# A change to a kernel

A Trainium2 kernel in raw Bass. Each change is traced through the code before it is run; then its result is given, and at the end why.

## The inputs

From the reference program:

~~~python
D_MODEL = 2048
BATCH = 1
SEQ = 256
DEPTH = 2
HEAD_DIM = 64
ATTN_WIDTH = D_MODEL // 2
N_Q_HEADS = ATTN_WIDTH // HEAD_DIM
N_KV_HEADS = N_Q_HEADS // 4
Q_PER_KV = N_Q_HEADS // N_KV_HEADS
KV_WIDTH = N_KV_HEADS * HEAD_DIM
WINDOW = 128
ATTN_BLOCK = 128
SSM_WIDTH = D_MODEL - ATTN_WIDTH
SSM_HEAD_DIM = 64
SSM_HEADS = SSM_WIDTH // SSM_HEAD_DIM
SSM_GROUPS = 4
HEADS_PER_GROUP = SSM_HEADS // SSM_GROUPS
D_STATE = 128
CONV_WIDTH = 4
CHUNK = 128
CONV_CH = SSM_WIDTH + 2 * SSM_GROUPS * D_STATE
MIX_WIDTH = ATTN_WIDTH + SSM_WIDTH
SPLIT_SIZES = (ATTN_WIDTH, KV_WIDTH, KV_WIDTH, SSM_WIDTH, CONV_CH, SSM_HEADS)
IN_PROJ_WIDTH = sum(SPLIT_SIZES)
SPLIT_POINTS = tuple(int(s) for s in np.cumsum(SPLIT_SIZES)[:-1])
D_FF = ((8 * D_MODEL // 3 + 255) // 256) * 256
EPS = 1e-6
DT_MIN = 0.001
DT_MAX = 0.1
kernel_name = 'hybrid_swa_sink_mamba2_parallel_heads'
_drawn_inputs = setup_inputs
def setup_inputs(seed: int = 0) -> dict:
    key = jax.random.key(seed)
    ks = jax.random.split(key, 20)
    f32 = jnp.float32
    def nrm(k, shape, scale):
        return jax.random.normal(k, shape, f32) * scale
    log_dt = jax.random.uniform(ks[9], (DEPTH, SSM_HEADS), f32,
                                float(np.log(DT_MIN)), float(np.log(DT_MAX)))
    dt0 = jnp.exp(log_dt)
    dt_bias = dt0 + jnp.log(-jnp.expm1(-dt0))
    return {
        'x': nrm(ks[0], (BATCH, SEQ, D_MODEL), 1.0),
        'attn_norm_w': 1.0 + nrm(ks[1], (DEPTH, D_MODEL), 0.02),
        'w_in': nrm(ks[2], (DEPTH, D_MODEL, IN_PROJ_WIDTH), D_MODEL ** -0.5),
        'q_norm_w': 1.0 + nrm(ks[3], (DEPTH, HEAD_DIM), 0.02),
        'k_norm_w': 1.0 + nrm(ks[4], (DEPTH, HEAD_DIM), 0.02),
        'sinks': nrm(ks[5], (DEPTH, N_Q_HEADS), 0.5),
        'conv_w': nrm(ks[6], (DEPTH, CONV_WIDTH, CONV_CH), CONV_WIDTH ** -0.5),
        'conv_b': nrm(ks[7], (DEPTH, CONV_CH), 0.02),
        'dt_bias': dt_bias,
        'a_log': jnp.log(jax.random.uniform(ks[8], (DEPTH, SSM_HEADS), f32, 1.0, 16.0)),
        'd_skip': 1.0 + nrm(ks[10], (DEPTH, SSM_HEADS), 0.1),
        'ssm_norm_w': 1.0 + nrm(ks[11], (DEPTH, SSM_WIDTH), 0.02),
        'w_out': nrm(ks[12], (DEPTH, MIX_WIDTH, D_MODEL), MIX_WIDTH ** -0.5),
        'ffn_norm_w': 1.0 + nrm(ks[13], (DEPTH, D_MODEL), 0.02),
        'w_gate': nrm(ks[14], (DEPTH, D_MODEL, D_FF), D_MODEL ** -0.5),
        'w_up': nrm(ks[15], (DEPTH, D_MODEL, D_FF), D_MODEL ** -0.5),
        'w_down': nrm(ks[16], (DEPTH, D_FF, D_MODEL), D_FF ** -0.5),
    }
def setup_inputs(seed=0):
    import zlib
    import numpy as np
    out = dict(_drawn_inputs(seed))
    spreads = {}
    factors = {'q_norm_w': 8.0,
     'k_norm_w': 8.0,
     'sinks': 87.978,
     'ssm_norm_w': 3.326,
     'ffn_norm_w': 3.181}
    for name, (base, spread) in spreads.items():
        noise = np.random.default_rng([zlib.crc32(name.encode()), seed]).standard_normal(out[name].shape)
        drawn = base * np.exp(spread * noise) if base else spread * noise
        out[name] = __import__('jax').numpy.asarray(drawn.astype(out[name].dtype))
    for name, factor in factors.items():
        out[name] = (out[name] * factor).astype(out[name].dtype)
    return out
~~~

## The kernel

This version passes the check below. Parts that the changes do not touch are left out, as marked.

~~~python
import math
from contextlib import ExitStack
import concourse.bass as bass
from concourse import mybir
ALU = mybir.AluOpType
ACT = mybir.ActivationFunctionType
F32 = mybir.dt.float32
F32R = mybir.dt.float32r
BF16 = mybir.dt.bfloat16
AX_X = mybir.AxisListType.X
P = 128
N = 512
HEAD = 64
Q_PER_KV = 4
# ... lines 15 to 20 left out
B_, C_ = 2, 3
def hybrid_decoder(nc, x, attn_norm_w, w_in, q_norm_w, k_norm_w, sinks, conv_w, conv_b, dt_bias, a_log,
                   d_skip, ssm_norm_w, w_out, ffn_norm_w, w_gate, w_up, w_down, out):
    DEPTH, D, _ = w_in.shape
    T = x.shape[1] // P
    TOK = T * P
    KT = D // P
    HQ = sinks.shape[1]
    HKV = HQ // Q_PER_KV
    HS = dt_bias.shape[1]
    GROUPS = 4
# ... lines 32 to 36 left out
    CT = N // P
# ... lines 38 to 48 left out
    FT = FF // P
# ... lines 50 to 59 left out
    def in_bank(layer, g):
        return bank_of(layer, g)
# ... lines 62 to 75 left out
    with ctx:
        def sb(name, shape, dt=F32, align=32):
            return ctx.enter_context(nc.sbuf_tensor(name, shape, dt, align_bytes=align))
        def sem(name):
            return ctx.enter_context(nc.semaphore(name))
        ps = ctx.enter_context(nc.psum_tensor("ps", [P, 8, N], F32))
# ... lines 82 to 87 left out
        w_lo = sb("w_lo", [P, RING, 2, N], F32R, 512)
        sb("w_lo_gap", [P, P])
        at_w, w_size = 33280, RING * 2 * N * 4 + P * 4
        w_hi_s = nc.alloc_sbuf_tensor_at("w_hi_s", [P, RING, 2, N], F32R, offset=at_w + 64)
        w_lo_s = nc.alloc_sbuf_tensor_at("w_lo_s", [P, RING, 2, N], F32R, offset=at_w + w_size + 64)
# ... lines 93 to 95 left out
        h_hi = sb("h_hi", [P, KT, TOK], F32R, 128)
        h_lo = sb("h_lo", [P, KT, TOK], F32R, 128)
        stage = sb("stage", [P, 2, T, N])
# ... lines 99 to 103 left out
        MEANS = [D, HEAD, GW]
# ... lines 105 to 125 left out
        rsb = sb("rsb", [P, TOK])
        ea = sb("ea", [P, HS])
        cums = sb("cums", [P, 3, HS])
        crest = sb("crest", [P, T, HS])
        PIECE = 32
        cpart = sb("cpart", [P, T, 4, PIECE], BF16)
        pick = sb("pick", [P, HS], BF16)
# ... lines 133 to 141 stand in the diff
        at_lo = at_hi + FT * TILE
        m_hi = f_hi = nc.alloc_sbuf_tensor_at("f_hi", [P, FT, TOK], F32R, offset=at_hi)
        m_lo = f_lo = nc.alloc_sbuf_tensor_at("f_lo", [P, FT, TOK], F32R, offset=at_lo)
        sp = nc.alloc_sbuf_tensor_at("sp", [P, 6, T, HS], F32, offset=at_lo + FT * TILE)
# ... lines 146 to 148 left out
        def under(name, shape):
            size = 4 * math.prod(shape[1:])
            for at, end in free.items():
                if at + size <= end:
                    placed[name] = at
                    del free[at]
                    free[at + size] = end
                    return nc.alloc_sbuf_tensor_at(name, shape, F32, offset=at)
            raise ValueError(name)
        acc = under("acc", [P, CT, TOK])
        bt = under("bt", [P, GROUPS, TOK])
        ctm = under("ctm", [P, GROUPS, TOK])
        ys = under("ys", [P, T, HS * HEAD])
        kT = under("kT", [P, HKV, TOK])
        qT = under("qT", [P, HQ // 2, TOK])
        sc = under("sc", [P, 2, 2, 3 * P])
        decay = under("decay", [P, 2, HPG, P])
        pT = under("pT", [P, 2, 3 * P])
# ... lines 167 to 173 stand in the diff
        cumT = nc.alloc_sbuf_tensor_at("cumT", [P, TOK], BF16, offset=placed["dtT"])
        raw_landed = [sem(f"raw_landed{i}") for i in range(RING)]
        hi_split = sem("hi_split")
        lo_split = sem("lo_split")
        pair_used = sem("pair_used")
        act_evac = sem("act_evac")
        mixed_added, down_added = sem("mixed_added"), sem("down_added")
        x_landed = [sem(f"x_landed{n}") for n in range(4)]
        rows_landed = sem("rows_landed")
        params_landed = sem("params_landed")
        set_up, ident_ready, const_ready = sem("set_up"), sem("ident_ready"), sem("const_ready")
        vec_psum, vec_ready = sem("vec_psum"), sem("vec_ready")
        xT_psum, h_hi_ready, h_lo_ready = sem("xT_psum"), sem("h_hi_ready"), sem("h_lo_ready")
        x_squares, x_sums, rs_ready = sem("x_squares"), sem("x_sums"), sem("rs_ready")
        wdt_hi_ready, wdt_lo_ready, dt_psum = sem("wdt_hi_ready"), sem("wdt_lo_ready"), sem("dt_psum")
        dtT_ready, dt_turned = sem("dtT_ready"), sem("dt_turned")
        cpart_ready, cumT_psum, cumT_ready = sem("cpart_ready"), sem("cumT_psum"), sem("cumT_ready")
        dt_abs, dt_exp, dta_ready = sem("dt_abs"), sem("dt_exp"), sem("dta_ready")
        cum_psum, cum_ready, ecum_ready = sem("cum_psum"), sem("cum_ready"), sem("ecum_ready")
        ch_psum, conv_ready, silu_ready = sem("ch_psum"), sem("conv_ready"), sem("silu_ready")
        tok_psum, tok_ready = sem("tok_psum"), sem("tok_ready")
        seg_psum, decay_ready, mt_ready = sem("seg_psum"), sem("decay_ready"), sem("mt_ready")
        xdt_ready, y_psum, state_ready, y_ready = sem("xdt_ready"), sem("y_psum"), sem("state_ready"), sem("y_ready")
# ... lines 197 to 204 stand in the diff
        gate_scaled, gate_silu, ff_ready = sem("gate_scaled"), sem("gate_silu"), sem("ff_ready")
        ff_hi, ff_lo = sem("ff_hi"), sem("ff_lo")
        stored = sem("stored")
        dve_step, pool_step, act_step = sem("dve_step"), sem("pool_step"), sem("act_step")
# ... lines 209 to 211 left out
            def done(self, ins):
                self.n += 1
                ins.then_inc(self.s, 1)
                self.eng.wait_ge(self.s, self.n)
        def load_x(eng, n):
            cols = slice(n * N, (n + 1) * N)
# ... lines 218 to 220 left out
        def _(sp):
# ... lines 222 to 226 left out
            def load_rows(layer):
# ... lines 228 to 235 left out
                for at, src in ((V_Q, q_norm_w), (V_K, k_norm_w)):
                    sp.dma_start(vrows[at:at + 1, :].rearrange("o (w d) -> o w d", w=2),
                                 src[one, :].unsqueeze(1).broadcast_to([1, 2, HEAD])).then_inc(rows_landed, 16)
            def store(n):
                sp.wait_ge(down_added, (DEPTH - 1) * DCH + n + 1)
                sp.dma_start(out[0, :, n * N:(n + 1) * N].rearrange("(t p) d -> p t d", p=P),
                             xr[:, :, n * N:(n + 1) * N]).then_inc(stored, 16)
            def source(layer, p):
# ... lines 244 to 246 left out
                elif p < P_FF:
                    w, r, col = w_out, OUT_ROWS[p % PPG], (p - P_OUT) // PPG * N
# ... lines 249 to 251 left out
                else:
                    n, q = (p - P_DOWN) // DOWN, (p - P_DOWN) % DOWN
                    w, r, col = w_down, 2 * q, n * N
                return w[one, r * P:(r + 2) * P, col:col + N]
# ... lines 256 to 267 left out
        def _(pool):
            own = Steps(pool, pool_step)
            def once(ins, n=[0]):
                n[0] += 1
                ins.then_inc(set_up, 1)
                pool.wait_ge(set_up, n[0])
            for s, credit in ((lo_split, RING), (pair_used, RING)):
                pool.memset(numbers[:, 5:6], 0.0).then_inc(s, credit)
                once(pool.memset(numbers[:, 6:7], 0.0))
            once(pool.memset(ident[:, :], 0.0))
            once(pool.affine_select(out=ident[:, :], in_=ident[:, :], compare_op=ALU.not_equal, fill=1.0, base=0,
                                    pattern=[[-1, P]], channel_multiplier=1))
            pool.memset(numbers[:, 7:8], 0.0).then_inc(ident_ready, 1)
            once(pool.memset(tri[:, :], 1.0))
            once(pool.affine_select(out=tri[:, :], in_=tri[:, :], compare_op=ALU.is_ge, fill=0.0, base=0,
                                    pattern=[[1, P]], channel_multiplier=-1))
            once(pool.tensor_copy(identb[:, :], ident[:, :]))
            load_x(pool, 1)
            once(pool.memset(maskb[:, :, :], 0.0))
            once(pool.affine_select(out=maskb[:, :, :], in_=maskb[:, :, :], compare_op=ALU.is_ge, fill=NEG, base=0,
                                    pattern=[[0, HPG], [1, P]], channel_multiplier=-1))
            once(pool.iota(dist[:, 0:P], pattern=[[1, P]], base=0, channel_multiplier=-1,
                           allow_small_or_imprecise_dtypes=True))
            once(pool.iota(dist[:, P:3 * P], pattern=[[1, 2 * P]], base=-P, channel_multiplier=-1,
                           allow_small_or_imprecise_dtypes=True))
            once(pool.affine_select(out=dist[:, 0:P], in_=dist[:, 0:P], compare_op=ALU.is_ge, fill=NEG, base=0,
                                    pattern=[[-1, P]], channel_multiplier=1))
            once(pool.affine_select(out=dist[:, P:3 * P], in_=dist[:, P:3 * P], compare_op=ALU.is_ge, fill=NEG,
                                    base=P, pattern=[[-1, 2 * P]], channel_multiplier=1))
            once(pool.affine_select(out=dist[:, P:3 * P], in_=dist[:, P:3 * P], compare_op=ALU.is_gt, fill=NEG,
# ... lines 298 to 304 stand in the diff
            once(pool.tensor_tensor(pick[:, :], crest[:, 0, :], ident[:, 2 * PIECE:2 * PIECE + HS], ALU.add))
            once(pool.memset(wdt_s[:, KT * 2 * HS:].bitcast(F32), 0.0))
            load_x(pool, 3)
            pool.memset(numbers[:, 7:8], 0.0).then_inc(const_ready, 1)
            for layer in range(DEPTH):
                one = slice(layer, layer + 1)
                for dst, src in ((dtb, dt_bias), (alog, a_log), (dskip, d_skip), (sink, sinks)):
                    pool.dma_start(dst[:, :], src[one, :].partition_broadcast(P)).then_inc(params_landed, 16)
                pool.dma_start(wdt[:, :, :], w_in[one, :, DT_COL:DT_COL + HS].rearrange("o (k p) n -> p (o k) n", p=P)) \
                    .then_inc(params_landed, 16)
                def power(out_, v, total, n, done):
                    def const(i):
                        c = numbers[:, i:i + 1]
                        return c.broadcast_to([P, v.shape[1]]) if len(v.shape) == 2 else \
                            c.unsqueeze(2).broadcast_to([P, v.shape[1], v.shape[2]])
                    own.done(pool.tensor_tensor(v, total, const(MEANS.index(n)), ALU.mult))
                    own.done(pool.tensor_tensor(v, v, const(3), ALU.add))
# ... lines 322 to 324 left out
                def norm_qk(k):
                    st = stage[:, k % 2]
                    heads = HKV if k == 0 else 8
                    pool.wait_ge(qk_sums, layer * 3 + k + 1)
                    power(rq[:, :, 0:heads], rqv[:, :, 0:heads], ssq[:, :, 0:heads], HEAD,
                          lambda i: own.done(i))
                    for t in range(T):
                        scale = rq[:, t, 0:heads].unsqueeze(2).broadcast_to([P, heads, HEAD])
                        src = st[:, t, 0:heads * HEAD].rearrange("p (h d) -> p h d", d=HEAD)
                        if k == 0:
                            for twice in range(2):
                                dst = acc[:, 2 * t:2 * t + 2, :].rearrange("p a (j w d) -> p (a j) w d", w=2, d=HEAD)
                                last = pool.tensor_tensor(dst[:, :, twice, :], src, scale, ALU.mult)
                        else:
                            last = pool.tensor_tensor(src, src, scale, ALU.mult)
                    last.then_inc(qk_scaled, 1)
                def scan_inputs(u):
# ... lines 342 to 344 left out
                    def spread(v):
                        return v.unsqueeze(2).broadcast_to([P, HPG, HEAD])
                    def heads(v):
                        return v.rearrange("p (h d) -> p h d", d=HEAD)
# ... lines 349 to 356 left out
                    pool.tensor_tensor(heads(xdt[:, b, :]), x_in, spread(dt[:, c, hs]), ALU.mult).then_inc(xdt_ready, 1)
                    if c == 0:
                        pool.tensor_tensor(heads(xde[:, :]), x_in, spread(dte[:, hs]), ALU.mult).then_inc(xdt_ready, 1)
                    pool.tensor_tensor(heads(dx[:, b, :]), x_in, spread(dskip[:, hs]), ALU.mult).then_inc(xdt_ready, 1)
# ... lines 361 to 386 left out
        def _(pe):
# ... lines 388 to 397 left out
            def turned(bank, tiles, s, parts=1):
                for i, (at, src) in enumerate(tiles):
                    done = nc.tensor.transpose(ps[0:src.shape[1], bank + at // N, at % N:at % N + src.shape[0]],
                                               src, ident[0:src.shape[0], 0:src.shape[0]])
                    if (i + 1) % (len(tiles) // parts) == 0:
                        done.then_inc(s, 1)
# ... lines 404 to 422 left out
            def conv_out(layer, j):
                pe.wait_ge(silu_ready, layer * 4 + (j + 1))
                if j == B_:
                    tiles = [(g * P, bt[:, g, 0:P]) for g in range(GROUPS)]
                else:
                    tiles = [(t * N + m * P, acc[:, m, t * P:(t + 1) * P]) for t in range(T) for m in range(CT)]
# ... lines 429 to 439 left out
            def cumulate(layer):
# ... lines 441 to 444 left out
                nc.tensor.matmul(ps[:, 6, 2 * HS:3 * HS], tri[:, P - 1:P].broadcast_to([P, P]), dta_[:, 0, :], start=True, stop=True) \
# ... lines 446 to 453 left out
            def scan_a(layer, u):
# ... lines 455 to 464 left out
                for k in range(HPG):
                    h = g * HPG + k
                    nc.tensor.matmul(ps[:, 6, k * P:(k + 1) * P], pick[:, h:h + 1].broadcast_to([P, P]),
# ... lines 468 to 471 left out
            def scan_b(layer, u):
# ... lines 473 to 475 left out
                for k in range(HPG):
                    nc.tensor.matmul(ps[:, 7, 2 * P + k * HEAD:2 * P + (k + 1) * HEAD], decay[:, u % 2, k, :],
                                     xdt[:, u % 2, k * HEAD:(k + 1) * HEAD], start=True, stop=True)
# ... lines 479 to 482 left out
                else:
                    pe.wait_ge(state_ready, layer * 4 + (g + 1))
                    last = nc.tensor.matmul(ps[:, 6, 0:GW], ctm[:, g, P:2 * P], state[:, :], start=True, stop=True)
                last.then_inc(y_psum, 1)
# ... lines 487 to 511 stand in the diff
                    last = nc.tensor.matmul(ps[:, 6 + half, P:3 * P], qT[rows, a, P:2 * P], kT[rows, j, :],
# ... lines 513 to 550 stand in the diff
                for k in range(2):
                    for m in range(CT):
                        for h, w in ((h_hi, w_hi_s), (h_lo, w_hi_s), (h_hi, w_lo_s)):
                            done = nc.tensor.matmul(ps[:, bank + m // 2, m % 2 * TOK:(m % 2 + 1) * TOK],
                                                    w[:, slot, k, m * P:(m + 1) * P], h[:, rows + k, :],
# ... lines 556 to 558 left out
            def spread_rs(layer):
                pe.wait_ge(rs_ready, layer * 2 + 2)
                for t in range(T):
                    last = nc.tensor.transpose(ps[:, 6, t * P:(t + 1) * P], rs[:, t:t + 1].broadcast_to([P, P]),
                                               ident[:, :])
                last.then_inc(rsb_psum, 1)
            def turn_vecs(layer):
                pe.wait_ge(rows_landed, layer * 112 + 112)
                turned(6, [(0, vrows[:, :])], vec_psum)
# ... lines 568 to 570 left out
            for layer in range(DEPTH):
# ... lines 572 to 577 left out
                for g in range(G_IN):
                    if g >= 2:
                        pe.wait_ge(act_evac, layer * G_IN + (g - 1))
                    elif layer:
# ... lines 582 to 584 left out
                    for q in range(PPG):
# ... lines 586 to 588 left out
                        products(q % RING, base + p, 2 * q, in_bank(layer, g), h_hi, h_lo, q == 0, q == PPG - 1)
# ... lines 590 to 598 left out
                            cumulate(layer)
                        if p == 19:
                            turn_cum(layer)
                        if 8 <= p < 40 and p % 8 == 0:
# ... lines 603 to 620 stand in the diff
                    else:
                        pe.wait_ge(mixed_added, layer * DCH + (n - 1))
                    for q, r in enumerate(OUT_ROWS):
                        p = P_OUT + n * PPG + q
                        if n == 0 and r < 8:
                            pe.wait_ge(ma_lo, layer * 8 + (r + 2))
                        if n == 0 and r >= 8:
# ... lines 628 to 640 stand in the diff
                            if n == 1:
                                pe.wait_ge(mg_lo, layer * 4 + 4)
                                pe.wait_ge(ma_lo, layer * 8 + 8)
                            turn_x(layer, 1, n - 1)
# ... lines 645 to 665 left out
                for n in range(DCH):
                    if n == 0:
                        pe.wait_ge(gate_scaled, layer * FCH + FCH)
                    elif n == 1:
# ... lines 670 to 684 left out
        def _(act):
            own = Steps(act, act_step)
            def split(pair):
# ... lines 688 to 691 left out
                nc.scalar.copy(split_buffers(pair % PAIRS)[0][:, slot, :, :], raw[:, slot, :, :]).then_inc(hi_split, 1)
            def turned_hi(dst, row, bank, vec, turned_, first, s):
                for b in range(2):
                    act.wait_ge(turned_, first + b)
                    for k in range(2):
                        m = 2 * b + k
                        last = nc.scalar.activation(dst[:, row + m, :], ps[:, bank + b, k * TOK:(k + 1) * TOK],
                                                    ACT.Copy, scale=vecs[:, vec + m:vec + m + 1])
# ... lines 700 to 703 left out
            def squares(layer, out_, src, total, last=False):
                ins = nc.scalar.activation(out_, src, ACT.Square, accum_out=total)
                if last:
                    ins.then_inc(x_squares, 1)
                else:
                    own.done(ins)
            def x_square(layer, i):
                t, half = i // 2, i % 2
                for n in (2 * half, 2 * half + 1):
                    act.wait_ge(x_landed[n], 16)
                squares(layer, stage[:, 0].rearrange("p t n -> p (t n)"), xr[:, t, half * 2 * N:(half + 1) * 2 * N],
                        ssx[:, t, half:half + 1], i == 3)
            def x_chunk_squares(layer, norm, n):
# ... lines 717 to 720 left out
                for t in range(T):
                    squares(layer, stage[:, 0, t, :], xr[:, t, n * N:(n + 1) * N], ssx[:, t, n:n + 1],
                            n == DCH - 1 and t == T - 1)
            def evacuate(layer, g):
# ... lines 725 to 731 left out
                if g in (7, 8):
                    act.wait_ge(qkT_psum, layer * 3 + (g - 5))
                width = HKV * HEAD if g == 4 else N
                for t in range(T):
# ... lines 736 to 742 stand in the diff
                    for t in range(T):
                        v = ps[:, in_bank(layer, g) + t, 0:width]
                        last = nc.scalar.activation(v, v, ACT.Square, scale=rs[:, t:t + 1])
                    last.then_inc(qk_squares, 1)
            def silu(layer, j):
                act.wait_ge(conv_ready, layer * 4 + (j + 1))
                dst = bt if j == B_ else ctm if j == C_ else acc
                nc.scalar.activation(dst[:, :, :], acc[:, :, :], ACT.Silu).then_inc(silu_ready, 1)
            def to_tokens(layer, j):
                act.wait_ge(tok_psum, layer * 3 + (j + 1))
                if j == B_:
                    last = nc.scalar.copy(btok[:, :, :], ps[:, 4, :].rearrange("p (g s) -> p g s", g=GROUPS))
                else:
                    for t in range(T):
                        last = nc.scalar.copy(ys[:, t, j * N:(j + 1) * N], ps[:, 4 + t, :])
                last.then_inc(tok_ready, 1)
            def scale_qk(layer, k):
# ... lines 760 to 766 stand in the diff
                g, c = u // 2, u % 2
                act.wait_ge(seg_psum, layer * 8 + (u + 1))
                for k in range(HPG):
                    h = g * HPG + k
                    last = nc.scalar.activation(decay[:, u % 2, k, :], ps[:, 6, k * P:(k + 1) * P], ACT.Exp,
                                                bias=ncum[:, c, h:h + 1])
                last.then_inc(decay_ready, 1)
            def exps(layer, a):
                act.wait_ge(sc_ready, layer * 8 + (a + 1))
# ... lines 776 to 789 stand in the diff
                    for g in range(2):
                        ins = nc.scalar.activation(stage[:, 1 - z, t, g * GW:(g + 1) * GW],
                                                   ys[:, t, z * N + g * GW:z * N + (g + 1) * GW], ACT.Square,
                                                   accum_out=ssg[:, z, t, g:g + 1])
                ins.then_inc(g_squares, 1)
            def g_hi(layer, z):
                turned_hi(m_hi, 8 + CT * z, 4, V_SSM + CT * z, gT_psum, layer * 4 + (2 * z + 1), mg_hi)
            def rsb_out(layer):
                act.wait_ge(rsb_psum, layer + 1)
                nc.scalar.copy(rsb[:, :], ps[:, 6, 0:TOK]).then_inc(rsb_ready, 1)
# ... lines 800 to 803 left out
            def ff_high(layer, c):
                act.wait_ge(ff_ready, layer * FCH + c + 1)
                nc.scalar.copy(f_hi[:, CT * c:CT * (c + 1), :],
# ... lines 807 to 811 left out
            own.done(nc.scalar.copy(vecs[:, :], ps[:, 6, 0:VROWS]))
            nc.scalar.mul(qw[:, :], vecs[:, V_Q:V_Q + 1], HEAD ** -0.5).then_inc(vec_ready, 1)
# ... lines 814 to 817 left out
            for layer in range(DEPTH):
                base = layer * PAIRS
                for p in range(PAIRS):
# ... lines 821 to 829 left out
                    if p == 6:
                        act.wait_ge(params_landed, layer * 80 + 80)
                        nc.scalar.copy(wdt_parts[:, :, 0, :], wdt[:, :, :]).then_inc(wdt_hi_ready, 1)
                    if p % 8 == 7 and p < 63:
                        evacuate(layer, p // 8)
                    if p == 12:
                        act.wait_ge(dt_abs, layer + 1)
                        nc.scalar.activation(sp[:, 1, :, :], sp[:, 0, :, :], ACT.Exp, scale=-1.0)
                        nc.scalar.activation(ea[:, :], alog[:, :], ACT.Exp).then_inc(dt_exp, 1)
                    if p == 20:
                        act.wait_ge(cumT_psum, layer + 1)
                        nc.scalar.copy(cumT[:, :], ps[:, 7, 0:TOK]).then_inc(cumT_ready, 1)
                    if p == 19:
                        act.wait_ge(cum_ready, layer + 1)
                        nc.scalar.activation(ecum[:, :], cums[:, 1, :], ACT.Exp)
                        nc.scalar.activation(dte[:, :], togo[:, :], ACT.Exp).then_inc(ecum_ready, 1)
                    if 13 <= p < 38 and p % 8 == 5:
# ... lines 847 to 853 stand in the diff
                        if p % 2 == 0:
                            decays(layer, u)
                        elif u % 2 == 0:
                            act.wait_ge(y_psum, layer * 8 + (u + 1))
# ... lines 858 to 875 stand in the diff
                        x_chunk_squares(layer, 1, (p - 82) // 8)
                    if P_FF <= p < P_DOWN:
                        c, q = (p - P_FF) // PER_FF, (p - P_FF) % PER_FF
                        if c == 0 and q == PPG:
# ... lines 880 to 886 left out
                    if layer + 1 < DEPTH and p == P_DOWN + 1:
                        act.wait_ge(vec_psum, layer + 2)
                        own.done(nc.scalar.copy(vecs[:, :], ps[:, 6, 0:VROWS]))
                        nc.scalar.mul(qw[:, :], vecs[:, V_Q:V_Q + 1], HEAD ** -0.5).then_inc(vec_ready, 1)
# ... lines 891 to 897 left out
        def _(dve):
            own = Steps(dve, dve_step)
            v_ = nc.vector
            def split_lo(pair):
# ... lines 902 to 904 left out
                v_.tensor_tensor(lo[:, slot, :, :], raw[:, slot, :, :], hi[:, slot, :, :].bitcast(F32),
                                 ALU.subtract).then_inc(lo_split, 1)
            def turned_lo(dst, hi, row, bank, vec, hi_ready, first, s):
                for b in range(2):
                    dve.wait_ge(hi_ready, first + b)
                    for k in range(2):
                        m = 2 * b + k
                        last = v_.scalar_tensor_tensor(dst[:, row + m, :], ps[:, bank + b, k * TOK:(k + 1) * TOK],
                                                       vecs[:, vec + m:vec + m + 1], hi[:, row + m, :].bitcast(F32),
                                                       ALU.mult, ALU.subtract)
# ... lines 915 to 918 left out
            def x_sum(layer, norm, n):
                dve.wait_ge(x_squares, layer * 2 + (norm + 1))
                v_.tensor_reduce(xsum[:, :], ssx[:, :, 0:n], AX_X, ALU.add).then_inc(x_sums, 1)
# ... lines 922 to 925 left out
            def dt_out(layer):
                dve.wait_ge(const_ready, 1)
                dve.wait_ge(dt_psum, layer + 1)
                v_.tensor_copy(dtT[:, :], ps[:, 6, 0:TOK]).then_inc(dtT_ready, 1)
# ... lines 930 to 959 left out
            def cum_out(layer):
# ... lines 961 to 963 left out
                v_.tensor_tensor(togo[:, :], cums[:, 2, :], cums[:, 0, :], ALU.subtract).then_inc(cum_ready, 1)
# ... lines 965 to 969 left out
            def conv(layer, j, m):
# ... lines 971 to 978 left out
                for s in range(1, CONV_W):
                    ins = v_.scalar_tensor_tensor(acc[:, m, s:TOK], u[:, 0:TOK - s], tap(CONV_W - 1 - s),
# ... lines 981 to 983 left out
                    else:
                        own.done(ins)
            def qk_sum(layer, k):
# ... lines 987 to 989 left out
                heads = HKV if k == 0 else 8
                for t in range(T):
                    last = v_.tensor_reduce(ssq[:, t, 0:heads], ps[:, in_bank(layer, 4 + k) + t, 0:heads * HEAD]
                                            .rearrange("p (h d) -> p h d", d=HEAD), AX_X, ALU.add)
                last.then_inc(qk_sums, 1)
            def mask_cb(layer, u):
                dve.wait_ge(decay_ready, layer * 8 + (u + 1))
                d = decay[:, u % 2, :, :]
                v_.tensor_tensor(d, d, ps[:, 7, 0:P].unsqueeze(1).broadcast_to([P, HPG, P]), ALU.mult) \
                    .then_inc(mt_ready, 1)
            def y_out(layer, u):
# ... lines 1001 to 1004 left out
                if c == 0:
                    v_.tensor_tensor(y, within, d, ALU.add).then_inc(y_ready, 1)
                else:
                    own.done(v_.tensor_tensor(d, within, d, ALU.add))
                    own.done(v_.tensor_tensor(
                        y.rearrange("p (h d) -> p h d", d=HEAD), ps[:, 6, 0:GW].rearrange("p (h d) -> p h d", d=HEAD),
                        ecum[:, g * HPG:(g + 1) * HPG].unsqueeze(2).broadcast_to([P, HPG, HEAD]), ALU.mult))
                    v_.tensor_tensor(y, y, d, ALU.add).then_inc(y_ready, 1)
            def score(layer, a):
                dve.wait_ge(sc_psum, layer * 8 + (a + 1))
                if a:
                    dve.wait_ge(p_ready, layer * 8 + a)
                for half in range(2):
                    last = v_.scalar_tensor_tensor(sc[:, a % 2, half, :], dist[:, :], SLOPES[2 * a + half],
                                                   ps[:, 6 + half, 0:3 * P], ALU.mult, ALU.add)
                own.done(last)
                for t in range(T):
                    last = v_.tensor_reduce(mx[:, 0, :, t], sc[:, a % 2, :, t * P:(2 * t + 1) * P], AX_X, ALU.max)
                own.done(last)
                snk = sink[:, 2 * a:2 * a + 2].unsqueeze(2).broadcast_to([P, 2, T])
                own.done(v_.tensor_tensor(mx[:, 1, :, :], mx[:, 0, :, :], snk, ALU.max))
                v_.tensor_scalar(mx[:, 2, :, :], mx[:, 1, :, :], -1.0, None, ALU.mult)
                v_.tensor_tensor(mx[:, 3, :, :], snk, mx[:, 1, :, :], ALU.subtract).then_inc(sc_ready, 1)
            def p_out(layer, a):
# ... lines 1029 to 1046 stand in the diff
            def add_mixed(layer, n):
                dve.wait_ge(pair_used, layer * PAIRS + (P_OUT + (n + 1) * PPG + RING))
                for t in range(T):
                    v = xr[:, t, n * N:(n + 1) * N]
                    last = v_.tensor_tensor(v, v, ps[:, out_bank(layer, n) + t, :], ALU.add)
                last.then_inc(mixed_added, 1)
            def add_down(layer, n):
                dve.wait_ge(pair_used, layer * PAIRS + (P_DOWN + (n + 1) * DOWN + RING))
                for t in range(T):
                    v = xr[:, t, n * N:(n + 1) * N]
                    last = v_.scalar_tensor_tensor(v, ps[:, down_bank(layer, n) + t, :], rs[:, t:t + 1], v,
                                                   ALU.mult, ALU.add)
# ... lines 1059 to 1061 left out
            def scale_gate(layer, c):
# ... lines 1063 to 1066 left out
                v_.tensor_tensor(by_tile(stage[:, 0]), by_tile(ps[:, at:at + 2, :]),
                                 rsb[:, :].unsqueeze(1).broadcast_to([P, CT, TOK]), ALU.mult).then_inc(gate_scaled, 1)
            def form_ff(layer, c):
# ... lines 1070 to 1072 left out
                v_.tensor_tensor(stage[:, 1], ps[:, at:at + 2, :], stage[:, 0], ALU.mult).then_inc(ff_ready, 1)
            def ff_low(layer, c):
                dve.wait_ge(ff_hi, layer * FCH + c + 1)
                tiles = slice(CT * c, CT * (c + 1))
                v_.tensor_tensor(f_lo[:, tiles, :], by_tile(stage[:, 1]), f_hi[:, tiles, :].bitcast(F32),
                                 ALU.subtract).then_inc(ff_lo, 1)
            split_lo(0)
            x_lo(0, 0, 0)
            split_lo(1)
            x_lo(0, 0, 1)
            split_lo(2)
# ... lines 1084 to 1092 stand in the diff
                        x_lo(layer, 0, 2 + p // 2)
                    if layer and p == 1:
                        x_lo(layer, 0, 3)
                    if p == 6:
# ... lines 1097 to 1107 left out
                        cum_out(layer)
                    if p in (40, 48, 56):
                        qk_sum(layer, (p - 40) // 8)
                    if 40 <= p < 56:
# ... lines 1112 to 1127 stand in the diff
                        x_lo(layer, 1, (p - 81) // 8)
                    if p == 106:
                        x_sum(layer, 1, DCH)
                    if P_FF <= p < P_DOWN:
# ... lines 1132 to 1164 left out
~~~

## The check

Each version is built for the chip and then run in the instruction-level simulator with its race detector on. The run must end, and the outputs must be finite and agree with the reference within bounds. A version can fail by a data race, a semaphore race, a deadlock, NaN or inf, wrong values, a read of memory that it has not written, or a refusal by the build. The simulator fills memory that was never written with NaN and refuses most reads of bytes that still belong to an earlier tile.

## Change 1, to the kernel above

~~~diff
--- before.py
+++ after.py
@@ -133,9 +133,10 @@
         togo = sb("togo", [P, HS])
         ecum = sb("ecum", [P, HS])
         dte = sb("dte", [P, HS])
-        vaug = sb("vaug", [P, T, HKV, HEAD + 1])
+        vtok = sb("vtok", [P, T, HKV, HEAD])
         mx = sb("mx", [P, 4, 2, T])
         es = sb("es", [P, 2, 2, T])
+        p_total = sb("p_total", [P, 2, 2, T])
         den = sb("den", [P, 2, 2, T])
         TILE = TOK * 4
         at_hi = (229344 - 2 * FT * TILE) // 1024 * 1024
@@ -167,7 +168,6 @@
         btok = under("btok", [P, GROUPS, P])
         xdt = under("xdt", [P, 2, GW])
         dx = under("dx", [P, 2, GW])
-        ao = under("ao", [P, 2, T, P])
         xde = under("xde", [P, GW])
         state = under("state", [P, GW])
         dtT = under("dtT", [P, TOK])
@@ -197,8 +197,8 @@
         qk_squares, qk_sums, qk_scaled = sem("qk_squares"), sem("qk_sums"), sem("qk_scaled")
         qkT_psum, qkT_ready = sem("qkT_psum"), sem("qkT_ready")
         sc_psum, sc_ready, p_ready, pT_psum = sem("sc_psum"), sem("sc_ready"), sem("p_ready"), sem("pT_psum")
-        pT_act, pT_dve, pv_psum, ao_ready = sem("pT_act"), sem("pT_dve"), sem("pv_psum"), sem("ao_ready")
-        aoT_psum, ma_hi, ma_lo = sem("aoT_psum"), sem("ma_hi"), sem("ma_lo")
+        p_scaled, pT_act, pT_dve = sem("p_scaled"), sem("pT_act"), sem("pT_dve")
+        pv_psum, ma_hi, ma_lo = sem("pv_psum"), sem("ma_hi"), sem("ma_lo")
         gated, g_squares, g_normed = sem("gated"), sem("g_squares"), sem("g_normed")
         gT_psum, mg_hi, mg_lo = sem("gT_psum"), sem("mg_hi"), sem("mg_lo")
         rsb_psum, rsb_ready = sem("rsb_psum"), sem("rsb_ready")
@@ -298,7 +298,6 @@
                                     base=0, pattern=[[1, 2 * P]], channel_multiplier=-1))
             for i, value in enumerate([1.0 / n for n in MEANS] + [EPS, -0.5]):
                 once(pool.memset(numbers[:, i:i + 1], value))
-            once(pool.memset(vaug[:, :, :, HEAD:HEAD + 1], 1.0))
             load_x(pool, 2)
             once(pool.memset(cpart[:, :, :, :], 0.0))
             once(pool.tensor_tensor(crest[:, 0, :], ident[:, 0:HS], ident[:, PIECE:PIECE + HS], ALU.add))
@@ -487,25 +486,20 @@
             def turn_qk(layer, k):
                 pe.wait_ge(qk_scaled, layer * 3 + (k + 1))
                 if k == 2:
-                    pe.wait_ge(pT_act, layer * 8 + 1)
-                    pe.wait_ge(pT_dve, layer * 8 + 1)
+                    pe.wait_ge(sc_ready, layer * 8 + 2)
                 elif k == 1:
                     pe.wait_ge(qkT_ready, layer * 3 + 1)
                 if k == 0:
                     tiles = chunk_tiles(lambda t: acc[:, 2 * t:2 * t + 2, :].rearrange("p a c -> p (a c)"))
                 else:
                     tiles = chunk_tiles(lambda t: stage[:, k % 2, t, :])
-                turned(4, tiles, qkT_psum)
+                turned(6 if k == 2 else 4, tiles, qkT_psum)
             def scores(layer, a):
-                pe.wait_ge(qkT_ready, layer * 3 + (2 if a < 4 else 3))
+                pe.wait_ge(qkT_ready, layer * 3 + (2 if a < 2 else 3))
                 if a == 0:
                     pe.wait_ge(y_ready, layer * 8 + 8)
-                if a == 1:
-                    pe.wait_ge(sc_ready, layer * 8 + 1)
-                if a >= 2:
-                    pe.wait_ge(ao_ready, layer * 8 + (a - 1))
-                if a >= 3:
-                    pe.wait_ge(ma_lo, layer * 8 + (a - 2))
+                else:
+                    pe.wait_ge(sc_ready, layer * 8 + a)
                 for half in range(2):
                     rows, j = slice(half * HEAD, (half + 1) * HEAD), 2 * a // Q_PER_KV
                     nc.tensor.matmul(ps[:, 6 + half, 0:P], qT[rows, a, 0:P], kT[rows, j, 0:P], start=True, stop=True)
@@ -513,38 +507,29 @@
                                             start=True, stop=True)
                 last.then_inc(sc_psum, 1)
             def turn_p(layer, a):
-                pe.wait_ge(p_ready, layer * 8 + (a + 1))
-                if a == 1:
-                    pe.wait_ge(qkT_ready, layer * 3 + 3)
-                if a:
-                    pe.wait_ge(pT_act, layer * 8 + a)
-                    pe.wait_ge(pT_dve, layer * 8 + a)
+                pe.wait_ge(p_scaled, layer * 8 + (a + 1))
+                if a == 7:
+                    pe.wait_ge(mg_lo, layer * 4 + 2)
+                elif a:
+                    pe.wait_ge(ma_lo, layer * 8 + a)
                 turned(4, [(half * N + i * P, sc[:, a % 2, half, i * P:(i + 1) * P])
                            for half in range(2) for i in range(3)], pT_psum)
             def weigh_v(layer, a):
                 pe.wait_ge(pT_act, layer * 8 + (a + 1))
                 pe.wait_ge(pT_dve, layer * 8 + (a + 1))
-                if a < 7:
-                    pe.wait_ge(sc_ready, layer * 8 + (a + 2))
-                else:
-                    pe.wait_ge(ao_ready, layer * 8 + 7)
-                w = HEAD + 1
                 j = 2 * a // Q_PER_KV
-                for half in range(2):
-                    o = [ps[:, 6, (half * T + t) * w:(half * T + t + 1) * w] for t in range(T)]
-                    nc.tensor.matmul(o[0], pT[:, half, 0:P], vaug[:, 0, j, :], start=True, stop=True)
-                    nc.tensor.matmul(o[1], pT[:, half, P:2 * P], vaug[:, 0, j, :], start=True, stop=False)
-                    last = nc.tensor.matmul(o[1], pT[:, half, 2 * P:3 * P], vaug[:, 1, j, :], start=False, stop=True)
+                for keys in range(T):
+                    for half in range(2):
+                        last = nc.tensor.matmul(ps[half * HEAD:(half + 1) * HEAD, 4, keys * P:TOK], vtok[:, keys, j, :],
+                                                pT[:, half, keys * TOK:TOK + keys * P], start=(keys == 0),
+                                                stop=(keys == T - 1))
                 last.then_inc(pv_psum, 1)
-            def turn_ao(layer, a):
-                pe.wait_ge(ao_ready, layer * 8 + (a + 1))
-                if a >= 6:
-                    pe.wait_ge(ma_lo, layer * 8 + a)
-                turned(7, [(t * P, ao[:, a % 2, t, :]) for t in range(T)], aoT_psum)
             def turn_g(layer, z):
                 pe.wait_ge(g_normed, layer * 4 + 2 * (z + 1))
-                if z:
-                    pe.wait_ge(mg_lo, layer * 4 + 2)
+                if z == 0:
+                    pe.wait_ge(ma_lo, layer * 8 + 7)
+                else:
+                    pe.wait_ge(ma_lo, layer * 8 + 8)
                 turned(4, chunk_tiles(lambda t: ys[:, t, z * N:(z + 1) * N]), gT_psum, 2)
             def products_turned(slot, pair, rows, bank, first, last):
                 pe.wait_ge(lo_split, pair + (1 + RING))
@@ -603,18 +588,18 @@
                             conv_in(layer, p // 8 - 1)
                         if 14 <= p < 38 and p % 8 == 6:
                             conv_out(layer, p // 8 - 1)
-                        if p in (43, 51, 59):
+                        if p in (43, 51):
                             turn_qk(layer, (p - 43) // 8)
                         if 40 <= p < 56:
                             (scan_a, scan_b)[p % 2](layer, (p - 40) // 2)
-                        if 59 <= p and p % 2:
-                            weigh_v(layer, (p - 59) // 2)
-                        if 61 <= p and p % 2:
-                            turn_ao(layer, (p - 61) // 2)
                         if 56 <= p and p % 2 == 0:
                             scores(layer, (p - 56) // 2)
-                        if 58 <= p and p % 2 == 0:
-                            turn_p(layer, (p - 58) // 2)
+                        if 59 <= p and p % 2:
+                            turn_p(layer, (p - 59) // 2)
+                        if 60 <= p and p % 2 == 0:
+                            weigh_v(layer, (p - 60) // 2)
+                        if p == 59:
+                            turn_qk(layer, 2)
                 for n in range(DCH):
                     if n < 2:
                         pe.wait_ge(act_evac, layer * G_IN + (G_IN - 1 + n))
@@ -628,13 +613,12 @@
                             pe.wait_ge(mg_lo, layer * 4 + (r // 2 - 3))
                         products(q % RING, base + p, r, out_bank(layer, n), m_hi, m_lo, q == 0, q == PPG - 1)
                         if p == 72:
+                            weigh_v(layer, 6)
+                            turn_g(layer, 0)
+                        if p == 73:
                             turn_p(layer, 7)
-                        if p == 73:
+                        if p == 74:
                             weigh_v(layer, 7)
-                            turn_ao(layer, 6)
-                            turn_g(layer, 0)
-                        if p == 74:
-                            turn_ao(layer, 7)
                         if p == 76:
                             turn_g(layer, 1)
                         if n and q == 1:
@@ -736,7 +720,7 @@
                     last = nc.scalar.activation(stage[:, g % 2, t, 0:width], ps[:, in_bank(layer, g) + t, 0:width],
                                                 ACT.Silu if g >= 7 else ACT.Copy, scale=rs[:, t:t + 1])
                     if g == 4:
-                        last = nc.scalar.activation(vaug[:, t, :, 0:HEAD], ps[:, in_bank(layer, g) + t, width:N]
+                        last = nc.scalar.activation(vtok[:, t, :, :], ps[:, in_bank(layer, g) + t, width:N]
                                                     .rearrange("p (h d) -> p h d", d=HEAD), ACT.Copy, scale=rs[:, t:t + 1])
                 last.then_inc(act_evac, 1)
                 if 4 <= g < 7:
@@ -760,7 +744,7 @@
                 act.wait_ge(qkT_psum, layer * 3 + (k + 1))
                 for b in range(2):
                     dst = kT[:, 2 * b:2 * b + 2, :] if k == 0 else qT[:, 4 * (k - 1) + 2 * b:4 * (k - 1) + 2 * b + 2, :]
-                    last = nc.scalar.activation(dst, ps[:, 4 + b, :].rearrange("p (a c) -> p a c", a=2), ACT.Copy,
+                    last = nc.scalar.activation(dst, ps[:, (6 if k == 2 else 4) + b, :].rearrange("p (a c) -> p a c", a=2), ACT.Copy,
                                                 scale=vecs[:, V_K:V_K + 1] if k == 0 else qw[:, :])
                 last.then_inc(qkT_ready, 1)
             def decays(layer, u):
@@ -776,14 +760,15 @@
                 for half in range(2):
                     for t in range(T):
                         v = sc[:, a % 2, half, t * P:(2 * t + 1) * P]
-                        nc.scalar.activation(v, v, ACT.Exp, bias=mx[:, 2, half, t:t + 1])
+                        nc.scalar.activation(v, v, ACT.Exp, bias=mx[:, 2, half, t:t + 1],
+                                             accum_out=p_total[:, a % 2, half, t:t + 1])
                 nc.scalar.activation(es[:, a % 2, :, :], mx[:, 3, :, :], ACT.Exp).then_inc(p_ready, 1)
             def p_out(layer, a):
                 act.wait_ge(pT_psum, layer * 8 + (a + 1))
                 nc.scalar.copy(pT[:, 0, :], ps[:, 4, 0:3 * P]).then_inc(pT_act, 1)
             def ao_hi(layer, a):
-                act.wait_ge(aoT_psum, layer * 8 + (a + 1))
-                nc.scalar.copy(m_hi[:, a, :], ps[:, 7, 0:TOK]).then_inc(ma_hi, 1)
+                act.wait_ge(pv_psum, layer * 8 + (a + 1))
+                nc.scalar.copy(m_hi[:, a, :], ps[:, 4, 0:TOK]).then_inc(ma_hi, 1)
             def gate_squares(layer, z):
                 act.wait_ge(gated, layer * 2 + (z + 1))
                 for t in range(T):
@@ -847,7 +832,7 @@
                         silu(layer, p // 8 - 1)
                     if 14 <= p < 38 and p % 8 == 6 and p // 8 - 1 < 3:
                         to_tokens(layer, p // 8 - 1)
-                    if p in (43, 51, 59):
+                    if p in (43, 51):
                         scale_qk(layer, (p - 43) // 8)
                     if 40 <= p < 56:
                         u = (p - 40) // 2
@@ -858,18 +843,18 @@
                             nc.scalar.copy(state[:, :], ps[:, 6, 0:GW]).then_inc(state_ready, 1)
                     if 57 <= p < 73 and p % 2:
                         exps(layer, (p - 57) // 2)
-                    if 58 <= p < 74 and p % 2 == 0:
-                        p_out(layer, (p - 58) // 2)
-                    if 61 <= p < 75 and p % 2:
-                        ao_hi(layer, (p - 61) // 2)
+                    if 59 <= p < 75 and p % 2:
+                        p_out(layer, (p - 59) // 2)
+                    if p == 59:
+                        scale_qk(layer, 2)
+                    if 60 <= p < 76 and p % 2 == 0:
+                        ao_hi(layer, (p - 60) // 2)
                     if p in (63, 71):
                         evacuate(layer, p // 8)
-                    if p == 74:
-                        ao_hi(layer, 7)
+                    if p in (72, 76):
+                        g_hi(layer, (p - 72) // 4)
                     if p in (64, 72):
                         gate_squares(layer, (p - 64) // 8)
-                    if p in (73, 76):
-                        g_hi(layer, (p - 73) // 3)
                     if p in (81, 89, 97, 105):
                         x_hi(layer, 1, (p - 81) // 8)
                     if p in (82, 90, 98, 106):
@@ -1029,18 +1014,16 @@
                 dve.wait_ge(pT_psum, layer * 8 + (a + 1))
                 v_.tensor_copy(pT[:, 1, :], ps[:, 5, 0:3 * P]).then_inc(pT_dve, 1)
             def normalise(layer, a):
-                dve.wait_ge(pv_psum, layer * 8 + (a + 1))
-                if a >= 2:
-                    dve.wait_ge(aoT_psum, layer * 8 + (a - 1))
-                pv = ps[:, 6, 0:2 * T * (HEAD + 1)].rearrange("p (h t e) -> p h t e", h=2, t=T)
-                own.done(v_.tensor_tensor(den[:, 0, :, :], pv[:, :, :, HEAD], es[:, a % 2, :, :], ALU.add))
+                dve.wait_ge(p_ready, layer * 8 + (a + 1))
+                own.done(v_.tensor_tensor(den[:, 0, :, :], p_total[:, a % 2, :, :], es[:, a % 2, :, :], ALU.add))
                 own.done(v_.reciprocal(den[:, 1, :, :], den[:, 0, :, :]))
-                v_.tensor_tensor(ao[:, a % 2, :, :].rearrange("p t (h d) -> p h t d", h=2), pv[:, :, :, 0:HEAD],
-                                 den[:, 1, :, :].unsqueeze(3).broadcast_to([P, 2, T, HEAD]), ALU.mult) \
-                    .then_inc(ao_ready, 1)
+                for t in range(T):
+                    v = sc[:, a % 2, :, t * P:(2 * t + 1) * P]
+                    last = v_.tensor_tensor(v, v, den[:, 1, :, t:t + 1].broadcast_to([P, 2, (t + 1) * P]), ALU.mult)
+                last.then_inc(p_scaled, 1)
             def ao_lo(layer, a):
                 dve.wait_ge(ma_hi, layer * 8 + (a + 1))
-                v_.tensor_tensor(m_lo[:, a, :], ps[:, 7, 0:TOK], m_hi[:, a, :].bitcast(F32), ALU.subtract) \
+                v_.tensor_tensor(m_lo[:, a, :], ps[:, 4, 0:TOK], m_hi[:, a, :].bitcast(F32), ALU.subtract) \
                     .then_inc(ma_lo, 1)
             def g_lo(layer, z):
                 turned_lo(m_lo, m_hi, 8 + CT * z, 4, V_SSM + CT * z, mg_hi, layer * 4 + (2 * z + 1), mg_lo)
@@ -1084,9 +1067,10 @@
             for layer in range(DEPTH):
                 base = layer * PAIRS
                 for p in range(PAIRS):
+                    if 58 <= p < 74 and p % 2 == 0:
+                        normalise(layer, (p - 58) // 2)
                     if 58 <= p < 72 and p % 2 == 0:
                         score(layer, (p - 56) // 2)
-                        p_out(layer, (p - 58) // 2)
                     if base + p + LEAD < ALL:
                         split_lo(base + p + LEAD)
                     if layer == 0 and p in (0, 2):
@@ -1112,16 +1096,12 @@
                         (mask_cb, y_out)[p % 2](layer, (p - 40) // 2)
                     if p == 56:
                         score(layer, 0)
-                    if p == 72:
-                        p_out(layer, 7)
                     if 59 <= p < 75 and p % 2:
-                        normalise(layer, (p - 59) // 2)
-                    if 61 <= p < 75 and p % 2:
-                        ao_lo(layer, (p - 61) // 2)
-                    if p == 74:
-                        ao_lo(layer, 7)
-                    if p in (73, 76):
-                        g_lo(layer, (p - 73) // 3)
+                        p_out(layer, (p - 59) // 2)
+                    if 60 <= p < 76 and p % 2 == 0:
+                        ao_lo(layer, (p - 60) // 2)
+                    if p in (72, 76):
+                        g_lo(layer, (p - 72) // 4)
                     if P_OUT <= p < P_FF and p % 8 == 7:
                         add_mixed(layer, (p - P_OUT) // 8)
                     if p in (81, 89, 97, 105):
~~~

### Trace

1. Hunks in order.
 - SBUF: `vaug` [P,T,HKV,65] becomes `vtok` [P,T,HKV,64]; `p_total` [P,2,2,T] is added; `ao` leaves the `under` list.
 - Semaphores: `ao_ready` and `aoT_psum` go, `p_scaled` comes.
 - Pool: the ones memset of `vaug` goes.
 - PE: `turn_qk(2)` moves to banks 6,7; `scores`, `turn_p`, `turn_g` get new waits; `weigh_v` writes bank 4 already transposed; `turn_ao` goes; the slots in p = 59..76 move.
 - ACT: `vtok` evacuation, `scale_qk(2)` from banks 6,7, `accum_out` in `exps`, `ao_hi` from bank 4, new slots.
 - DVE: `normalise` scales `sc` in place, `ao_lo` reads bank 4, new slots.

2. Space. `vaug` took 2·4·65·4 = 2080 bytes. `vtok` takes 2048 and `p_total` 2·2·2·4 = 32, so the total is 2080 again. Dropping `ao` (2·2·128·4 = 2048 bytes) only moves `xde`, `state`, `dtT` and the aliased `cumT` down if they shared its extent. `under` still hands out disjoint ranges inside the same free list, and `cumT` follows `placed["dtT"]`. No sizes grow.

3. Layout in `weigh_v`. `turn_p` places tile i of `sc` at column i·128. So `pT` 0:128 is keys 0 × queries 0, 128:256 keys 0 × queries 1, 256:384 keys 1 × queries 1. For keys=0, the moving slice is `0:256` into columns 0:256. For keys=1 it is `256:384` into columns 128:256. Both match. The stationary operand `vtok[:, keys, j, :]` is [128,64], so the output is [64 dims, queries] at partitions 0 or 64. Row half·64+d of tile a is head 2a+half, the order the removed `(h d)` view gave. `ao_hi` copies [128,256] into `m_hi[:, a, :]`.

4. Do the written bits survive? The order is keys 0/half 0 (start), keys 0/half 1 (start), keys 1/half 0, keys 1/half 1. The Trainium skill's PSUM page says that `first_mm` clears the bank only on the quadrants written. Half 0 writes quadrants 0–1, half 1 quadrants 2–3, so the second start leaves the first half's bits. The keys 1 matmuls find columns 128:256 set and add. No matmul with `stop` writes columns 0:128; the same page says `last_mm` has no observable effect on hardware. Two column tiles in one bank on disjoint partitions are allowed. Closed.

5. Denominator. The Exp of `sc[..., t*P:(2*t+1)*P]` sums along the free axis into `p_total[:, a % 2, half, t:t+1]`, replacing the ones column. No zeroing is needed: `squares` uses `accum_out` in the same overwriting way across layers. `p_ready` rides the later `es` activation on ACT's FIFO. `normalise` waits `layer * 8 + (a + 1)`, adds, waits, takes the reciprocal, waits, then scales. `den[:, 1, :, t:t+1]` is [P,2,1] broadcast to [P,2,(t+1)·128], equal to the `sc` slice. Is `p_total[a%2]` reused too early? `exps(2)` waits `sc_ready` 3, issued by DVE after `normalise(0)`'s waited add. Closed.

6. `sc` and `pT` reuse. `score(2)` overwrites `sc[0]`; DVE has already passed `p_out(0)`, which waits `pT_psum` 1, the end of `turn_p(0)`'s reads. `score` still waits `p_ready` a, protecting `mx`. `p_out(1)` overwrites `pT` after `pT_psum` 2; PE issues `weigh_v(0)` at p=60 and `turn_p(1)` at 61, and matmuls complete in program order by the TensorE page. The last pair is `weigh_v(6)` at 72 and `turn_p(7)` at 73. Closed.

7. Banks 6 and 7. `scores(1)` waits `sc_ready` 1. `turn_qk(2)` waits `sc_ready` 2, so `score(1)` has finished reading. `scores(2)` waits `qkT_ready` 3, so `scale_qk(2)` has finished reading. `scores(7)` waits `sc_ready` 7. Later `turn_x` waits `ma_lo` 8, after `score(7)` on DVE. Queries for a = 4..7 come from k=2, covered by the same wait.

8. Banks 4 and 5. `scores(0)` waits `qkT_ready` 2, so k=1 is out before `turn_p(0)`. `weigh_v(a)` waits both `pT_act` and `pT_dve`, then writes bank 4. `ao_hi` waits `pv_psum`, `ao_lo` waits `ma_hi`, and `turn_p(a)` waits `ma_lo` a. For a=7 PE first runs `turn_g(0)` behind `ma_lo` 7, then `turn_p(7)` behind `mg_lo` 2. `turn_g(1)` waits `ma_lo` 8; bank 5 was released by `pT_dve` 8 in `weigh_v(7)`. No two engines meet in one bank.

9. Deadlock, first trips.
 - PE 56 gives scores(0), DVE 56 score(0), ACT 57 exps(0), DVE 58 normalise(0).
 - PE 58 scores(1) feeds DVE 58 score(1).
 - PE 59 turn_p(0) then turn_qk(2); ACT 59 exps(1), p_out(0), scale_qk(2); DVE 59 p_out(0).
 - DVE 60 normalise(1) needs exps(1). score(2) needs PE 60 scores(2), which needs scale_qk(2).
 - PE 60 weigh_v(0), ACT 60 ao_hi(0), DVE 60 ao_lo(0), PE 61 turn_p(1) with `p_scaled` 2 and `ma_lo` 1. Closed.
 - Middle trip, a=3: DVE 64 normalise(3), PE 65 turn_p(3), ACT and DVE 65 p_out(3), PE 66 weigh_v(3), 66 ao_hi(3) and ao_lo(3). PE 67 then needs `ma_lo` 4. Closed.

10. Deadlock, last trips. PE 70 scores(7), DVE 70 score(7), ACT 71 exps(7), DVE 72 normalise(7). At 72: weigh_v(6), ao_hi(6), ao_lo(6), `ma_lo` 7, turn_g(0), g_hi(0), g_lo(0), `mg_lo` 2. At 73 turn_p(7) and p_out(7); at 74 weigh_v(7), ao_hi(7), ao_lo(7); at 76 turn_g(1). `ma_lo` reaches 6 before p=72 and 8 after 74, as before; `mg_lo` 2 comes one slot earlier, so the `OUT_ROWS` waits get nothing later than before.

11. One moved order needs care: at p=72 ACT now runs `g_hi(0)` before `gate_squares(1)`. Could pool's first normalisation need the second square sum? `turn_g(0)` waits only `g_normed` 2 of 4, and `g_squares` rises once per z. The pool lines that raise `g_normed` are left out. Nothing printed makes z=0 depend on z=1, since `ssg[:, z, ...]` is separate per z.

12. First reads and leftovers. `vtok` is written by `evacuate(4)` at p=39; PE waits `act_evac` layer·G_IN+5 before group 6, well before p=60. Layer 1's rewrite comes after `weigh_v(7)`, whose result passed through `ma_lo` 8. `stage[0]` for k=2 is held by evacuate(8)'s wait on `qkT_psum` 3. No printed line still names `ao`, `vaug`, `ao_ready` or `aoT_psum`. GpSimd touches no PSUM here.

13. Weighing. The riskiest new access is the partial accumulation of `weigh_v` in bank 4, between the `pT` copies and the next `turn_p`. The quadrant-wise clear closes its values, and `pe.wait_ge(ma_lo, layer * 8 + a)` closes its reuse. The remaining doubt is the unseen pool order in step 11. No fault was found in the printed lines, so the forecast is a pass.

Verdict before the run: it passes the check (chance of passing: 85 in 100).

### Result

The version passed the check.

## Why change 1 passed

A near version failed with a data race:

~~~text
PsumBankConflict: PSUM bank conflict (core 0): DVE READ(ps) and the earlier PE WRITE(ps) both use PSUM bank 6, partitions 0-31, and nothing orders them: the earlier instruction is PE instruction #991 and engine DVE is only synchronized with PE instructions through #990.
Prior Instruction I-2984 :  PE Matmult wait:S[pT_dve]>=1 out=[dt.float32@ps_set+3456:[[4096, 64], [1, 128]]] in=[dt.float32@pT_66_set:[[768, 128], [1, 128]], dt.float32@vtok_set:[[512, 128], [1, 64]]] start_tensor_calc=True stop_tensor_calc=True tile_size=(128, 64) tile_position=(0, 0) 
[cut]
~~~

From that version to this one (the hunks that bear on the fault; 5 others are left out):

~~~diff
--- before.py
+++ after.py
@@ -510,11 +509,8 @@
             def turn_p(layer, a):
                 pe.wait_ge(p_scaled, layer * 8 + (a + 1))
-                if a == 1:
-                    pe.wait_ge(qkT_ready, layer * 3 + 3)
                 if a == 7:
                     pe.wait_ge(mg_lo, layer * 4 + 2)
-                if a:
-                    pe.wait_ge(pT_act, layer * 8 + a)
-                    pe.wait_ge(pT_dve, layer * 8 + a)
+                elif a:
+                    pe.wait_ge(ma_lo, layer * 8 + a)
                 turned(4, [(half * N + i * P, sc[:, a % 2, half, i * P:(i + 1) * P])
                            for half in range(2) for i in range(3)], pT_psum)
@@ -522,17 +518,17 @@
                 pe.wait_ge(pT_act, layer * 8 + (a + 1))
                 pe.wait_ge(pT_dve, layer * 8 + (a + 1))
-                if a:
-                    pe.wait_ge(ma_lo, layer * 8 + a)
                 j = 2 * a // Q_PER_KV
-                for i, (keys, t) in enumerate(((0, 0), (0, 1), (1, 1))):
+                for keys in range(T):
                     for half in range(2):
-                        last = nc.tensor.matmul(ps[half * HEAD:(half + 1) * HEAD, 6 + t, 3 * P:4 * P], vtok[:, keys, j, :],
-                                                pT[:, half, i * P:(i + 1) * P], start=(keys == 0), stop=(keys == t))
+                        last = nc.tensor.matmul(ps[half * HEAD:(half + 1) * HEAD, 4, keys * P:TOK], vtok[:, keys, j, :],
+                                                pT[:, half, keys * TOK:TOK + keys * P], start=(keys == 0),
+                                                stop=(keys == T - 1))
                 last.then_inc(pv_psum, 1)
             def turn_g(layer, z):
                 pe.wait_ge(g_normed, layer * 4 + 2 * (z + 1))
                 if z == 0:
-                    pe.wait_ge(pT_act, layer * 8 + 7)
-                    pe.wait_ge(pT_dve, layer * 8 + 7)
+                    pe.wait_ge(ma_lo, layer * 8 + 7)
+                else:
+                    pe.wait_ge(ma_lo, layer * 8 + 8)
                 turned(4, chunk_tiles(lambda t: ys[:, t, z * N:(z + 1) * N]), gT_psum, 2)
             def products_turned(slot, pair, rows, bank, first, last):
@@ -773,5 +769,5 @@
             def ao_hi(layer, a):
                 act.wait_ge(pv_psum, layer * 8 + (a + 1))
-                nc.scalar.copy(m_hi[:, a, :].rearrange("p (t l) -> p t l", t=T), ps[:, 6:8, 3 * P:4 * P]).then_inc(ma_hi, 1)
+                nc.scalar.copy(m_hi[:, a, :], ps[:, 4, 0:TOK]).then_inc(ma_hi, 1)
             def gate_squares(layer, z):
                 act.wait_ge(gated, layer * 2 + (z + 1))
@@ -1028,6 +1024,5 @@
             def ao_lo(layer, a):
                 dve.wait_ge(ma_hi, layer * 8 + (a + 1))
-                v_.tensor_tensor(m_lo[:, a, :].rearrange("p (t l) -> p t l", t=T), ps[:, 6:8, 3 * P:4 * P],
-                                 m_hi[:, a, :].rearrange("p (t l) -> p t l", t=T).bitcast(F32), ALU.subtract) \
+                v_.tensor_tensor(m_lo[:, a, :], ps[:, 4, 0:TOK], m_hi[:, a, :].bitcast(F32), ALU.subtract) \
                     .then_inc(ma_lo, 1)
             def g_lo(layer, z):
~~~

The easiest break is `weigh_v`'s result bank. The near version wrote `ps[half * HEAD:(half + 1) * HEAD, 6 + t, 3 * P:4 * P]`. The message's offset 3456 is 6·512 + 384, bank 6 from column 384, and `pT_dve` >= 1 fits `weigh_v(0)`. In this version's slots, PE at p=60 issues `scores(2)` first and `weigh_v(0)` next; the near version's slots are not printed. The DVE reader is likely `score(2)`, reading `ps[:, 6 + half, 0:3 * P]`: its `sc_psum` wait covers `scores(2)` and not the following matmul, which agrees with #990 against #991. The columns are disjoint, but the rule, in both the message and the Trainium skill's PSUM page, goes by bank and 32-partition quadrant.

This version writes bank 4, `keys * P:TOK`, and `ao_hi` and `ao_lo` read it there. ACT's copy out of bank 4 ends before `weigh_v` passes `pe.wait_ge(pT_act, layer * 8 + (a + 1))`. `ao_hi` waits `pv_psum`, `ao_lo` waits `ma_hi`, and the next `turn_p` waits `pe.wait_ge(ma_lo, layer * 8 + a)`; the last one waits `mg_lo` instead, behind `turn_g(0)` and its own `ma_lo` wait. DVE's `score` therefore never meets `weigh_v`. In the kernel before the change, `weigh_v` also used bank 6, but it waited `pe.wait_ge(sc_ready, layer * 8 + (a + 2))`, or `ao_ready` for the last tile.

The trace in hindsight. The forecast was right. Step 8 decided it: it follows bank 4 from `turn_p` through `pT_act`, `pv_psum`, `ma_hi` and `ma_lo`; step 7 does the same for banks 6 and 7. No step that decides the result is false, but step 2 is too narrow: `under` puts the rest of a used extent back at the end of `free`, so if `free` has several extents, dropping `ao` can also move the later buffers to another extent, and not only down; the ranges stay disjoint either way. Step 11 rested on the left-out Pool lines that raise `g_normed`, and step 10 on the left-out `OUT_ROWS`; the pass settles both for the simulator. Step 5 took the overwriting of `accum_out` by analogy with `squares`, and the pass supports it there. Nothing was run on a chip.

To carry over. When a matmul result moves to another PSUM bank, list every engine that reads or writes that bank in the same period, whatever the columns, and find the wait that separates each from the new write.
